# A change to a kernel

A Trainium2 kernel in raw Bass. Each change is traced through the code before it is run; then its result is given, and at the end why.

## The inputs

From the reference program:

~~~python
D_MODEL = 1024
BATCH = 1
SEQ = 512
DEPTH = 2
DEC_BATCH = 8
DEC_SEQ = 1
PAST_LEN = 512
PAGE_SIZE = 128
N_MIXERS = 2
N_HEADS = 16
HEAD_DIM = D_MODEL // N_HEADS
D_FF = 2816
CONV_WIDTH = 31
D_PLE = 256
Q_BLOCK = 128
RMS_EPS = 1e-6
LN_EPS = 1e-5
LOGIT_BIAS_INIT = -7.0
N_ATTN_LAYERS = (DEPTH + 1) // 2
N_CONV_LAYERS = DEPTH // 2
kernel_name = "stickbreaking_conformer_macaron_step"
~~~

The reference program's inputs, by name, type and shape:

~~~text
x_prompt: float32 [1, 512, 1024]
x_sample: float32 [8, 1, 1024]
cache_k: float32 [1, 40, 128, 16, 64]
cache_v: float32 [1, 40, 128, 16, 64]
state_conv: float32 [1, 8, 30, 1024]
page_table: int32 [8, 4]
p_prompt: float32 [2, 1, 512, 256]
p_sample: float32 [2, 8, 1, 256]
norm_ffn1: float32 [2, 1024]
ffn1_wg: float32 [2, 1024, 2816]
ffn1_wu: float32 [2, 1024, 2816]
ffn1_wd: float32 [2, 2816, 1024]
norm_mix: float32 [2, 1024]
attn_w_qkv: float32 [1, 1024, 3072]
attn_q_norm: float32 [1, 64]
attn_k_norm: float32 [1, 64]
attn_logit_bias: float32 [1, 16]
attn_w_o: float32 [1, 1024, 1024]
conv_w_in: float32 [1, 1024, 2048]
conv_w_dw: float32 [1, 31, 1024]
conv_b_dw: float32 [1, 1024]
conv_ln_g: float32 [1, 1024]
conv_ln_b: float32 [1, 1024]
conv_w_out: float32 [1, 1024, 1024]
norm_ffn2: float32 [2, 1024]
ffn2_wg: float32 [2, 1024, 2816]
ffn2_wu: float32 [2, 1024, 2816]
ffn2_wd: float32 [2, 2816, 1024]
norm_ple: float32 [2, 1024]
ple_w_gate: float32 [2, 1024, 1024]
ple_w_proj: float32 [2, 256, 1024]
~~~

## The kernel

This version passes the check below. Parts that the changes do not touch are left out, as marked.

~~~python
from contextlib import ExitStack
import concourse.bass as bass
from concourse import mybir
F32 = mybir.dt.float32
F32R = mybir.dt.float32r
BF16 = mybir.dt.bfloat16
I32 = mybir.dt.int32
ACT = mybir.ActivationFunctionType
ALU = mybir.AluOpType
AX = mybir.AxisListType
ds = bass.ds
P = 128
D = 1024
KD = D // P
FF = 2816
KF = FF // P
KH = KF // 2
TP = 512
NT = TP // P
NS = 8
T = TP + NS
HALF = T // 2
# ... lines 23 to 27 left out
TAPS = 31
PAD = TAPS - 1
GROUPS = 7
TAPS_PE = 4 * GROUPS
Q = 32
GW = TP + 4 * (GROUPS - 1)
# ... lines 34 to 42 left out
def build(nc, io):
    ctx = ExitStack()
    with ctx:
        def sb(name, shape, dt=F32):
            return ctx.enter_context(nc.sbuf_tensor(name, shape, dt))
        def sem(name):
            return ctx.enter_context(nc.semaphore(name))
# ... lines 50 to 55 left out
        square = sb("square", [P, 2, T])
# ... lines 57 to 60 left out
        s_up = sb("s_up", [P, T])
        s_act = sb("s_act", [P, T])
        s_prod = sb("s_prod", [P, T])
        p_tok = sb("p_tok", [P, NT, DP])
        ps_tok = sb("ps_tok", [NS, DP])
        ident = sb("ident", [P, P])
        ones = sb("ones", [P, P])
# ... lines 68 to 74 left out
        taps = sb("taps", [P, TAPS * KD])
        qk_gain = sb("qk_gain", [P, 2])
        bias = sb("bias", [P, NH])
        minus_bias = sb("minus_bias", [P, NH])
        eps = sb("eps", [P, 2])
        pages = sb("pages", [1, NS * PG], I32)
        def phase_memory(*specs):
            with ExitStack() as stack:
                return [stack.enter_context(nc.sbuf_tensor(n, s, d)) for n, s, d in specs]
        x_tok, xs_tok, vec_rows, tap_rows, not_before, taps_j = phase_memory(
# ... lines 85 to 91 stand in the diff
            ("kc", [P, PG, D], F32), ("vc", [P, PG, D], F32),
# ... lines 93 to 101 stand in the diff
                                  ("c_hi", [P, KD, T], F32R), ("c_lo", [P, KD, T], F32R))[len(conv_kept):]
        p_hi, p_lo, pp, out_tok, outs_tok = phase_memory(
            ("p_hi", [P, KP, T], F32R), ("p_lo", [P, KP, T], F32R), ("pp", [P, KD, T], F32),
            ("out_tok", [P, 2, NT, P], F32), ("outs_tok", [NS, D], F32))
        ps = ctx.enter_context(nc.psum_tensor("ps", [P, 4, 2, 512], F32))
        k_raw, v_f, qk_r = s_up, s_act, s_prod
        k_tok = log_ms[:, 0:TP].rearrange("p (n f) -> p n f", n=NT)
        v_tok = (s_gate[:, 0:TP].rearrange("p (n f) -> p n f", n=NT), sumsq[:, 0:TP].rearrange("p (n f) -> p n f", n=NT))
        kvs_tok = ps_tok[:, :].rearrange("p (c f) -> p c f", c=2)
        q_bc = p_tok[:, :, :].rearrange("p n f -> p (n f)")
        q_row = (square[0:NS, 1, 0:TP], sumsq[0:NS, 0:TP])
# ... lines 113 to 118 stand in the diff
        def halves(ap):
            return ap.rearrange("p (b n) -> p b n", b=2)
        def slot(s):
            return ps[:, s, :, 0:HALF]
        def flat(s, b=0):
            return ps[:, s, b, :]
        slab_in = [sem("slab_in0"), sem("slab_in1")]
        slab_hi = sem("slab_hi")
        slab_lo = sem("slab_lo")
        slab_used = sem("slab_used")
# ... lines 129 to 154 left out
        taps_rows_in = sem("taps_rows_in")
        g_rows_in = sem("g_rows_in")
        y_sum_ok = sem("y_sum_ok")
        d_sum_ok = sem("d_sum_ok")
        dev_ok = sem("dev_ok")
        mean_4_ok = sem("mean_4_ok")
        off_ok = sem("off_ok")
        tap4_in = sem("tap4_in")
        ident4_ok = sem("ident4_ok")
        at = {}
        slab = tile = norm = hid = xt = fn = 0
        for layer in range(2):
# ... lines 167 to 199 left out
        def load_slab(sp, n, j, src, kt):
            sp.wait_ge(slab_lo, n - 1)
            dst = w_raw[:, j, 0:kt * P].rearrange("p (k c) -> p k c", k=kt)
            sp.dma_start(dst, src).then_inc(slab_in[j], 16)
        def split_hi(act, n, half, j, cols=KD * P):
            act.wait_ge(slab_in[j], 16 * half + 16)
            act.wait_ge(slab_used, n - 1)
            act.activation(w_hi[:, j, 0:cols], w_raw[:, j, 0:cols], ACT.Copy).then_inc(slab_hi, 1)
        def split_lo(dve, n, j, cols=KD * P):
            dve.wait_ge(slab_hi, n + 1)
            dve.tensor_tensor(w_lo[:, j, 0:cols], w_raw[:, j, 0:cols], w_hi[:, j, 0:cols].bitcast(F32),
                              ALU.subtract).then_inc(slab_lo, 1)
        def products(pe, out, j, w0, kts, hi, lo, k0, first, last, wait_k=None, token_halves=(0, 1)):
# ... lines 213 to 222 left out
        def x_post_act(act, at_, layer, which, m, m2):
# ... lines 224 to 229 left out
            act.activation(square[:, m2, :], xm, ACT.Square).then_inc(sq_ok, 1)
        def x_post_dve(dve, at_, layer, which, m):
            dve.wait_ge(h_hi_ok, at_["xt"] + m + 1)
            dve.scalar_tensor_tensor(h_lo[:, ds(m, 1), :].rearrange("p a t -> p (a t)"),
                                     x[:, ds(m, 1), :].rearrange("p a t -> p (a t)"), gain_col(layer, which, m),
                                     h_hi[:, ds(m, 1), :].rearrange("p a t -> p (a t)").bitcast(F32),
                                     ALU.mult, ALU.subtract).then_inc(h_lo_ok, 1)
        def x_add_pool(pool, at_, m, m2, first=False):
            pool.wait_ge(sq_ok, at_["xt"] + m + 1)
            if first:
                if at_["norm"]:
                    pool.wait_ge(stat_mm, at_["norm"])
                pool.tensor_copy(sumsq[:, :], square[:, m2, :]).then_inc(acc_ok, 1)
            else:
                pool.wait_ge(acc_ok, at_["xt"] + m)
                pool.tensor_tensor(sumsq[:, :], sumsq[:, :], square[:, m2, :], ALU.add).then_inc(acc_ok, 1)
# ... lines 246 to 251 left out
        def stat_act(act, a):
            act.preload_act_table_set(LOG_EXP)
            act.wait_ge(stat_mm, a["norm"] + 1)
            act.activation(halves(log_ms[:, :]), slot(3), ACT.Ln, scale=1.0 / D, bias=eps[:, 0:1]).then_inc(log_ok, 1)
            act.wait_ge(log_ok, a["norm"] + 1)
            act.activation(rms[:, :], log_ms[:, :], ACT.Exp, scale=-0.5).then_inc(rms_ok, 1)
        def scaled(dve, out, s, n):
            dve.wait_ge(slab_used, n + 1)
            dve.tensor_tensor(halves(out), slot(s), halves(rms[:, :]), ALU.mult).then_inc(evac, 1)
        def add_to_x(dve, s, n, m, factor):
            dve.wait_ge(slab_used, n + 1)
            xm = x[:, ds(m, 1), :].rearrange("p a (b n) -> p (a b) n", b=2)
            dve.scalar_tensor_tensor(xm, slot(s), factor, xm, ALU.mult, ALU.add).then_inc(evac, 1)
# ... lines 265 to 278 left out
        def hidden_dve(dve, a, f):
            dve.wait_ge(act_fn, a["fn"] + f + 1)
            dve.wait_ge(evac, a["tile"] + 2 * f + 2)
            dve.tensor_tensor(s_prod[:, :], s_act[:, :], s_up[:, :], ALU.mult).then_inc(prod_ok, 1)
            dve.wait_ge(a_hi_ok, a["hid"] + f + 1)
            dve.tensor_tensor(a_lo[:, ds(f, 1), :].rearrange("p a t -> p (a t)"), s_prod[:, :],
                              a_hi[:, ds(f, 1), :].rearrange("p a t -> p (a t)").bitcast(F32),
                              ALU.subtract).then_inc(a_lo_ok, 1)
        def up_act(act, a, prev):
            n0 = a["slab"]
            for j in range(2) if prev else ():
                if n0:
                    split_hi(act, n0 + j, n0 // 2, j)
                elif j:
                    act.wait_ge(slab_in[j], 16)
                    act.activation(w_hi[:, j, 0:D], w_raw[:, j, 0:D], ACT.Copy).then_inc(slab_hi, 1)
# ... lines 295 to 307 left out
            n0, t0 = a["slab"], a["tile"]
# ... lines 309 to 325 left out
        def up_pe(pe, a):
            n0, t0 = a["slab"], a["tile"]
            def gate_or_up(f, c, s, wait_h=False, free=None):
# ... lines 329 to 331 left out
                ins = products(pe, slot(s), c, 0, range(KD), h_hi, h_lo, 0, True, True, wait_k)
                ins.then_inc(slab_used, 1)
# ... lines 334 to 346 left out
        def to_x_sp(sp, a, spt, w, loaded=0):
            n0 = a["slab"]
            with sp.Fori(loaded // 2, KD * spt // 2) as step:
                m = 2 // spt * step
                for j in range(2):
                    src = slab_src(w, m, j * KH, KH) if spt == 2 else slab_src(w, m + j)
# ... lines 353 to 406 left out
        def down_pe(pe, a, hidden):
            n0, t0 = a["slab"], a["tile"]
            with pe.Fori(0, KD // 2) as half:
                m = 2 * half
                for s in range(2):
                    pe.wait_ge(evac, t0 + m + s - 1)
                    for c in range(2):
                        pe.wait_ge(slab_lo, n0 + 2 * (m + s) + c + 1)
                        pe.wait_ge(a_lo_ok, hidden + KH * (c + 1))
                        products(pe, slot(s), c, 0, range(KH), a_hi, a_lo, c * KH, c == 0, c == 1).then_inc(slab_used, 1)
        L = at["load", 0]
        def load_sp(sp):
# ... lines 419 to 438 left out
            sp.dma_start(taps_rows[:, :], taps_j[:, :, :, :].rearrange("p j k i -> p (j k i)")).then_inc(taps_rows_in, 16)
# ... lines 440 to 442 left out
        def load_pool(pool):
            pool.memset(ident[:, :], 0.0).then_inc(const_set, 1)
# ... lines 445 to 461 left out
            pool.tensor_copy(ident_b[:, :], ident[:, :]).then_inc(const_ok, 1)
            pool.tensor_copy(before_b[:, :], not_before[:, :]).then_inc(const_ok, 1)
            pool.tensor_tensor(head_at[:, :], ident[:, 0:NH], ident[:, Q:Q + NH], ALU.add).then_inc(const_ok, 1)
            for n in (2, 3):
                pool.wait_ge(const_ok, 6 + n)
                pool.tensor_tensor(head_at[:, :], head_at[:, :], ident[:, n * Q:n * Q + NH], ALU.add).then_inc(const_ok, 1)
            pool.wait_ge(const_ok, 10)
            pool.wait_ge(vec_ok, 2)
            pool.tensor_copy(taps_j[:, :, :, :], taps[:, 0:TAPS_PE * KD].rearrange(
                "p (i j k) -> p j k i", i=GROUPS, j=4)).then_inc(taps_j_ok, 1)
        def load_pe(pe):
            pe.wait_ge(const_ok, 1)
            pe.wait_ge(first_in[0], 32)
            def turned(m):
# ... lines 476 to 479 left out
                pe.transpose(ps[:, m % 2, 1, 0:NS], xs_tok[:, m * P:(m + 1) * P], ident[0:NS, 0:NS]).then_inc(load_t, 1)
# ... lines 481 to 492 left out
            pe.matmul(ps[:, 2, 1, 0:NH], ones[0:1, :], bias[0:1, :], start=True, stop=True).then_inc(vec_t, 1)
        def load_dve(dve):
            def x_in(m):
                dve.wait_ge(load_t, m + 1)
                dve.tensor_copy(x[:, m, 0:TP], ps[:, m % 2, 0, :])
                dve.tensor_copy(x[:, m, TP:T], ps[:, m % 2, 1, 0:NS]).then_inc(evac, 1)
# ... lines 499 to 501 left out
            dve.tensor_copy(taps[:, :], ps[:, 2, 0, VECS:VECS + TAPS * KD]).then_inc(vec_ok, 1)
# ... lines 503 to 509 left out
            dve.tensor_scalar(minus_bias[:, :], ps[:, 2, 1, 0:NH], -1.0, None, ALU.mult).then_inc(vec_ok, 1)
# ... lines 511 to 598 left out
        TURNED = UNITS + 1
# ... lines 600 to 678 left out
            n0, t0 = M["slab"], M["tile"]
# ... lines 680 to 918 left out
        def attn_out_pe(pe):
# ... lines 920 to 924 left out
            for m in range(2):
                products(pe, slot(m), m, 0, range(KD), o_hi, o_lo, 0, True, True, None, (1,)).then_inc(slab_used, 1)
            with pe.Fori(1, KD // 2) as half:
                for j in range(2):
# ... lines 929 to 931 left out
                    products(pe, slot(j), j, 0, range(KD), o_hi, o_lo, 0, True, True).then_inc(slab_used, 1)
        def attn_act(act, prev):
            n0, t0 = M["slab"], M["tile"]
            def squares(m, src, c, t):
                act.wait_ge(evac, t + 1)
                act.activation(square[:, c, :], src[:, :], ACT.Square).then_inc(sq_qk, 1)
            def factor(m, s, dst):
# ... lines 939 to 941 left out
                act.activation(halves(log_ms[:, :]), slot(s), ACT.Ln, scale=1.0 / HD, bias=eps[:, 0:1]).then_inc(head_log, 1)
# ... lines 943 to 1013 left out
            def turned(hp, u):
# ... lines 1015 to 1017 left out
                src = bank(hp, TURNED + u).rearrange("p (s t) -> p s t", s=4)
# ... lines 1019 to 1021 left out
                else:
                    dst, src = a_t[:, :, 0:2, 0, :], src.rearrange("p (e s) t -> p e s t", e=2)
                act.activation(dst, src, ACT.Copy).then_inc(at_ok, 1)
# ... lines 1025 to 1100 left out
        def attn_dve(dve, prev_evac, prev_lo):
            n0, t0 = M["slab"], M["tile"]
            def normed(m, dst, src, factor, c):
                dve.wait_ge(head_r, m + 1)
                dve.scalar_tensor_tensor(dst, src[:, :], qk_gain[:, c:c + 1], factor[:, :],
                                         ALU.mult, ALU.mult).then_inc(qk_ok, 1)
# ... lines 1107 to 1149 left out
            def weights(hp, u):
# ... lines 1151 to 1153 left out
                dve.tensor_tensor(sg_p[:, u, 0:TP - 1], sg_p[:, u, 0:TP - 1], sg_m[:, n % 4, 1:TP],
                                  ALU.mult).then_inc(a_ok, 1)
            def page_scores(b, g):
                if on_gpsimd(b, g):
                    dve.wait_ge(kp_ok, kp_count(b, g))
                else:
                    dve.wait_ge(q_bc_in, 16 * b + 16)
                    dve.wait_ge(k_cache_in[g], 16 * b + 16)
                    dve.tensor_tensor(kc[:, g, :], kc[:, g, :], q_bc, ALU.mult).then_inc(kq_ok, 1)
# ... lines 1163 to 1166 left out
                dve.tensor_reduce(zs[:, b % 2, g, :], kc[:, g, :].rearrange("p (h d) -> p h d", d=HD),
                                  AX.X, ALU.add).then_inc(zs_ok, 1)
            def page_bias(b):
                z = zs[:, b % 2, :, :]
                dve.wait_ge(zs_ok, 5 * b + 4)
                dve.tensor_tensor(z, z, bias[:, :].unsqueeze(1).broadcast_to([P, PG, NH]), ALU.add).then_inc(zs_ok, 1)
            def page_sums(b):
# ... lines 1174 to 1176 left out
                dve.scalar_tensor_tensor(sps[:, :, :], zs[:, b % 2, :, :], 0.0, ls[:, :, :],
                                         ALU.max, ALU.add).then_inc(zw_ok, 1)
                dve.wait_ge(zw_ok, 4 * b + 1)
                dve.tensor_tensor(runs[:, 1, :], sps[:, 2, :], sps[:, 3, :], ALU.add).then_inc(zw_ok, 1)
                dve.tensor_copy(runs[:, 2, :], sps[:, 3, :])
                dve.wait_ge(zw_ok, 4 * b + 2)
                dve.tensor_tensor(runs[:, 0, :], runs[:, 1, :], sps[:, 1, :], ALU.add).then_inc(zw_ok, 1)
            def page_weights(b):
                z = zs[:, b % 2, :, :].rearrange("p g c -> p (g c)")
                dve.wait_ge(cs_mm, b + 1)
                dve.tensor_tensor(z, z, cs_ps, ALU.subtract).then_inc(zw_ok, 1)
            def sample_own(b):
# ... lines 1189 to 1191 left out
                for c in range(2):
                    dve.tensor_tensor(own_heads[c].rearrange("p j (h d) -> p j h d", d=HD),
# ... lines 1194 to 1196 left out
                                      ALU.mult).then_inc(sv_ok, 1)
            def sample_lo(b):
                dve.wait_ge(os_hi_ok, b + 1)
                dve.tensor_tensor(sample_at(o_lo, b), os_at(b), sample_at(o_hi, b).bitcast(F32),
                                  ALU.subtract).then_inc(os_lo_ok, 1)
# ... lines 1202 to 1205 left out
            def pair_lo(hp):
                dve.wait_ge(o_hi_ok, hp + 1)
                dve.tensor_tensor(o_lo[:, ds(hp, 1), 0:TP].rearrange("p a t -> p (a t)"), bank(hp, OUT),
                                  o_hi[:, ds(hp, 1), 0:TP].rearrange("p a t -> p (a t)").bitcast(F32),
                                  ALU.subtract).then_inc(o_lo_ok, 1)
# ... lines 1211 to 1257 left out
        def attn_pool(pool):
            pool.wait_ge(slab_used, M["slab"])
            pool.memset(aw[:, :, :, :], 0.0).then_inc(aw_set, 1)
            for b in range(NS):
# ... lines 1262 to 1266 left out
                for g in range(PG):
                    if on_gpsimd(b, g):
                        pool.wait_ge(k_cache_in[g], 16 * b + 16)
                        pool.tensor_tensor(kc[:, g, :], kc[:, g, :], q_bc, ALU.mult).then_inc(kp_ok, 1)
        C = at["mix", 1]
        state_in = sem("state_in")
        state_mm = sem("state_mm")
        state_ok = sem("state_ok")
# ... lines 1275 to 1280 stand in the diff
        sum_ok = sem("sum_ok")
        st_prod = sem("st_prod")
        ys_ok = sem("ys_ok")
        ln_mm = sem("ln_mm")
        yc_ok = sem("yc_ok")
        ysq_ok = sem("ysq_ok")
        var_ok = sem("var_ok")
        yn_ok = sem("yn_ok")
        c_fn = sem("c_fn")
        c_hi_ok = sem("c_hi_ok")
        c_lo_ok = sem("c_lo_ok")
        tail_mm = sem("tail_mm")
        tail_ok = sem("tail_ok")
        conv_out = sem("conv_out")
        early_mm = sem("early_mm")
        def conv_sp(sp):
            n0 = C["slab"]
            def both(k):
                for c in range(2):
                    src = io["conv_w_in"][0].rearrange("(k p) f -> p k f", p=P)[:, :, ds(c * D + k * P, P)]
                    load_slab(sp, n0 + 2 * k + c, c, src, KD)
            def shifted(k):
                sp.wait_ge(g_ok, 2 * k + 1)
                if k >= 2:
                    sp.wait_ge(taps_mm, k - 1)
                sp.dma_start(g_rows[k % 2], g_pad[:, k % 2, :]).then_inc(g_rows_in, 16)
                sp.wait_ge(g_rows_in, 16 * k + 16)
# ... lines 1308 to 1320 stand in the diff
            shifted(0)
            sp.wait_ge(state_in, 16)
            for b in range(NS // 2):
# ... lines 1324 to 1333 stand in the diff
            sp.dma_start(io["new_conv_prompt"][0, 0], cv_tok[0:PAD, :]).then_inc(conv_out, 16)
            sp.dma_start(io["new_conv_sample"][0, :, PAD - 1, :], cv_tok[PAD:, :]).then_inc(conv_out, 16)
        def conv_pe(pe):
            n0, t0 = C["slab"], C["tile"]
            def tile(k, c, wait_h=False):
                pe.wait_ge(slab_lo, n0 + 2 * k + c + 1)
                pe.wait_ge(evac, t0 + 2 * k + c - 1)
                wait_k = (lambda k: pe.wait_ge(h_lo_ok, C["xt"] - KD + k + 1)) if wait_h else None
# ... lines 1342 to 1348 stand in the diff
                    pe.wait_ge(y_ok, k - 1)
                for i in range(GROUPS):
                    for g in range(4):
# ... lines 1352 to 1361 stand in the diff
            tile(0, 1)
            tile(1, 0)
            pe.wait_ge(state_in, 16)
            R = 4 * PAD
            for s in range(2):
                if s:
                    pe.wait_ge(rms_ok, C["norm"] + 1)
                for k in range(s * 4, s * 4 + 4):
                    for a in range(2):
                        ins = pe.transpose(ps[:, 2 + s, k // 2 % 2, (k % 2) * 2 * R + a * R:(k % 2) * 2 * R + (a + 1) * R],
                                           st_rows[:, a, k * P:(k + 1) * P], ident[0:R, 0:R])
# ... lines 1373 to 1375 left out
            for k in range(2, KD):
                tile(k, 0)
                tile(k, 1)
                if k == 5:
                    pe.wait_ge(y_sum_ok, 4)
                    across(2, y_sum)
                taps_pe(k - 1)
            pe.wait_ge(g_ok, 2 * KD)
            pe.wait_ge(evac, t0 + 2 * KD)
# ... lines 1385 to 1396 stand in the diff
            for s in range(4):
                sp.wait_ge(slab_lo, CO["slab"] + s - 1)
                sp.dma_start(w_raw[:, s % 2, 0:D].rearrange("p (k c) -> p k c", k=2),
                             w.rearrange("(k p) f -> p k f", p=P)[:, 2 * s:2 * s + 2, 0:4 * P]).then_inc(slab_in[s % 2], 16)
            for m in range(4, KD):
                load_slab(sp, CO["slab"] + m, m % 2, slab_src(w, m), KD)
        def conv_out_pe(pe):
            n0, t0 = CO["slab"], CO["tile"]
            pe.wait_ge(tail_ok, 1)
            def add(s, kk, m):
                return products(pe, slot(m), s % 2, (kk * 4 + m) * P, range(1), c_hi, c_lo, 2 * s + kk,
                                s == 0 and kk == 0, s == 3 and kk == 1)
            for s in range(3):
                pe.wait_ge(slab_lo, n0 + s + 1)
                for kk in range(2):
                    pe.wait_ge(c_lo_ok, 2 * s + kk + 1)
                    for m in range(4):
                        ins = add(s, kk, m)
                ins.then_inc(slab_used, 1)
            pe.wait_ge(slab_lo, n0 + 4)
            pe.wait_ge(c_lo_ok, KD)
            for m in range(4):
                for kk in range(2):
                    ins = add(3, kk, m)
                ins.then_inc(early_mm if m < 3 else slab_used, 1)
            for m in range(4, KD):
                pe.wait_ge(slab_lo, n0 + m + 1)
                pe.wait_ge(evac, t0 + (m - 3 if m < 6 else m - 1))
                products(pe, slot(m % 2), m % 2, 0, range(KD), c_hi, c_lo, 0, True, True).then_inc(slab_used, 1)
# ... lines 1426 to 1439 left out
        def conv_out_dve(dve):
            n0 = CO["slab"]
            def add(m):
                if m < 3:
                    dve.wait_ge(early_mm, m + 1)
                else:
                    dve.wait_ge(slab_used, n0 + m + 1)
                s = m if m < 4 else m % 2
                xm = halves(x[:, m, :])
                dve.tensor_tensor(xm, slot(s), xm, ALU.add).then_inc(evac, 1)
# ... lines 1450 to 1465 left out
        def conv_act(act, prev):
# ... lines 1467 to 1477 left out
            def squared(k):
                act.wait_ge(dev_ok, k + 1)
                if k >= 2:
                    act.wait_ge(d_sum_ok, k - 1)
                act.activation(square[:, k % 2, :], dev[:, :], ACT.Square).then_inc(ysq_ok, 1)
# ... lines 1483 to 1490 left out
            for j in range(2):
                split_hi(act, CO["slab"] + j, CO["slab"] // 2, j)
            squared(KD - 1)
            act.wait_ge(tail_mm, 1)
            act.activation(cv_tok[:, :], ps[0:PAD + NS, 0, :, :].rearrange("p b t -> p (b t)"), ACT.Copy).then_inc(tail_ok, 1)
            act.preload_act_table_set(LOG_EXP)
            act.wait_ge(off_ok, 1)
            act.activation(s_act[:, :], dev[:, :], ACT.Square).then_inc(off_ok, 1)
# ... lines 1499 to 1506 left out
                act.wait_ge(c_fn, k + 1)
                act.activation(c_hi[:, k, :], y[:, k, :], ACT.Copy).then_inc(c_hi_ok, 1)
        def conv_dve(dve, prev_evac, prev_lo):
            n0, t0 = C["slab"], C["tile"]
            for j in range(2):
                prev_evac(j)
# ... lines 1513 to 1519 stand in the diff
                    dve.wait_ge(state_mm, s + 1)
                    for b in range(2):
                        ins = dve.tensor_copy(st[:, s * 4 + b * 2:s * 4 + b * 2 + 2, :, :],
# ... lines 1523 to 1528 stand in the diff
                dve.tensor_tensor(y[:, :, TP:T], y[:, :, TP:T], gains[:, 8 * KD:9 * KD].unsqueeze(2).broadcast_to(
                    [P, KD, NS]), ALU.add).then_inc(ys_ok, 1)
            def tap(w, k):
                return taps[:, w * KD + k:w * KD + k + 1]
            def gated(k):
                dve.wait_ge(act_fn, C["fn"] + k + 1)
                if k >= 2:
                    dve.wait_ge(g_rows_in, 16 * (k - 1))
                dve.tensor_tensor(g_pad[:, k % 2, PAD:PAD + TP], s_up[:, 0:TP], s_act[:, 0:TP], ALU.mult).then_inc(g_ok, 1)
                dve.tensor_tensor(g_last[:, k, :], s_up[:, TP - PAD:T], s_act[:, TP - PAD:T], ALU.mult).then_inc(g_ok, 1)
            def deviation(k):
                dve.wait_ge(mean_4_ok, 1)
                dve.wait_ge(y_ok, k + 1)
                if k:
                    dve.wait_ge(ysq_ok, k)
                dve.tensor_tensor(dev[:, :], y[:, k, :], mean_4[:, :], ALU.subtract).then_inc(dev_ok, 1)
            def own_taps(k):
                o0 = (TAPS - TAPS_PE) * k
                for i, w in enumerate(range(TAPS_PE, TAPS)):
                    acc = (own_a, own_b)[i % 2][:, k % 2, :]
                    src = g_pad[:, k % 2, w:w + TP]
                    if i < 2:
                        dve.wait_ge(g_ok, 2 * k + 1)
                        ins = dve.tensor_scalar(acc, src, tap(w, k), gains[:, 8 * KD + k:8 * KD + k + 1] if i == 0 else None,
# ... lines 1553 to 1557 left out
            def finish(k):
# ... lines 1559 to 1561 left out
                dve.tensor_tensor(own_b[:, k % 2, :], own_b[:, k % 2, :], ps[:, 3, k % 2, :], ALU.add).then_inc(sum_ok, 1)
# ... lines 1563 to 1567 left out
                dve.tensor_tensor(y[:, k, 0:TP], own_a[:, k % 2, :], own_b[:, k % 2, :], ALU.add).then_inc(y_ok, 1)
# ... lines 1569 to 1574 left out
            for k in range(1, KD):
# ... lines 1576 to 1587 left out
                if k == 5:
                    dve.wait_ge(ln_mm, 1)
                    dve.tensor_scalar(halves(mean_4[:, :]), slot(2), 2.0 / D, None, ALU.mult).then_inc(mean_4_ok, 1)
# ... lines 1591 to 1593 left out
            for j in range(2):
                split_lo(dve, CO["slab"] + j, j)
            finish(KD - 1)
            deviation(KD - 1)
            dve.wait_ge(ln_mm, 2)
            dve.wait_ge(ysq_ok, KD)
            dve.scalar_tensor_tensor(halves(dev[:, :]), slot(2), 1.0 / D, halves(mean_4[:, :]),
# ... lines 1601 to 1621 stand in the diff
        def conv_lo(dve, k):
# ... lines 1623 to 1637 stand in the diff
                if k == 0:
                    pool.wait_ge(stat_mm, C["norm"] + 1)
                    pool.tensor_copy(y_sum[:, :], y[:, 0, :]).then_inc(y_sum_ok, 1)
                else:
                    pool.wait_ge(y_sum_ok, k)
                    if k == 4:
                        pool.wait_ge(ln_mm, 1)
                    pool.tensor_tensor(y_sum[:, :], y_sum[:, :], y[:, k, :], ALU.add).then_inc(y_sum_ok, 1)
            def add_d(k):
                pool.wait_ge(ysq_ok, k + 1)
                if k == 0:
                    pool.wait_ge(rms_ok, C["norm"] + 1)
                    pool.tensor_copy(d_sum[:, :], square[:, 0, :]).then_inc(d_sum_ok, 1)
                else:
                    pool.wait_ge(d_sum_ok, k)
                    pool.tensor_tensor(d_sum[:, :], d_sum[:, :], square[:, k % 2, :], ALU.add).then_inc(d_sum_ok, 1)
            for k in range(5):
                add_y(k)
# ... lines 1656 to 1663 stand in the diff
        def ple_sp(sp, a, layer):
            n0 = a["slab"]
            for g in range(2):
                src = io["ple_w_proj"][layer].rearrange("(k p) f -> p k f", p=P)[:, :, g * 4 * P:(g + 1) * 4 * P]
                sp.wait_ge(slab_lo, n0 + g - 1)
                sp.dma_start(w_raw[:, g, 0:KP * 4 * P].rearrange("p (k c) -> p k c", k=KP), src).then_inc(slab_in[g], 16)
            with sp.Fori(0, KD // 2) as half:
# ... lines 1671 to 1680 left out
        def ple_pe(pe, a, layer):
            n0, t0 = a["slab"], a["tile"]
            pe.wait_ge(p_in, 32 * (layer + 1))
            for k in range(KP):
                for n in range(NT):
                    pe.transpose(ps[:, 2 + k, 0, n * P:(n + 1) * P], p_tok[:, n, k * P:(k + 1) * P], ident[:, :])
                pe.transpose(ps[:, 2 + k, 1, 0:NS], ps_tok[:, k * P:(k + 1) * P], ident[0:NS, 0:NS]).then_inc(p_t, 1)
            for m in range(KD):
# ... lines 1689 to 1700 left out
                ins.then_inc(slab_used if q == 3 else pp_mm, 1)
            def gate(m, s, wait_h=False):
                pe.wait_ge(slab_lo, n0 + 3 + m)
                pe.wait_ge(evac, t0 + KD + m - 1)
                wait_k = (lambda k: pe.wait_ge(h_lo_ok, at["down2", layer]["xt"] + k + 1)) if wait_h else None
                products(pe, slot(s), s, 0, range(KD), h_hi, h_lo, 0, True, True, wait_k).then_inc(slab_used, 1)
            def turned(m):
# ... lines 1708 to 1711 left out
                pe.transpose(ps[0:NS, 2 + m % 2, 1, 0:P], x[:, m, TP:T], ident[:, :]).then_inc(y_mm, 1)
# ... lines 1713 to 1727 left out
        def ple_act(act, a, layer, prev):
            n0 = a["slab"]
            split_hi(act, n0, n0 // 2, 0)
            for k in range(KP):
                act.wait_ge(p_t, KP * layer + k + 1)
                act.activation(p_hi[:, k, 0:TP], ps[:, 2 + k, 0, :], ACT.Copy).then_inc(p_hi_ok, 1)
                act.activation(p_hi[:, k, TP:T], ps[:, 2 + k, 1, 0:NS], ACT.Copy).then_inc(p_hi_ok, 1)
# ... lines 1735 to 1758 left out
            for m in range(KD):
                if m < KD - 2 or layer == 0 and m < KD - 1:
                    split_hi(act, n0 + 4 + m, n0 // 2 + 2 + m // 2, m % 2)
                if layer == 0 and m == KD - 1:
                    act.wait_ge(slab_used, n0 + 2 + KD)
# ... lines 1764 to 1777 left out
        def ple_dve(dve, a, layer, prev_evac, prev_lo):
            n0, t0 = a["slab"], a["tile"]
# ... lines 1780 to 1782 left out
            for k in range(KP):
                for c, (lo, hi, src) in enumerate(((p_lo[:, k, 0:TP], p_hi[:, k, 0:TP], ps[:, 2 + k, 0, :]),
                                                   (p_lo[:, k, TP:T], p_hi[:, k, TP:T], ps[:, 2 + k, 1, 0:NS]))):
                    dve.wait_ge(p_hi_ok, 2 * (KP * layer + k) + c + 1)
                    dve.tensor_tensor(lo, src, hi.bitcast(F32), ALU.subtract).then_inc(p_lo_ok, 1)
# ... lines 1788 to 1790 left out
            for m in range(KD):
                g, q = divmod(m, 4)
                dve.wait_ge(slab_used, n0 + g + 1) if q == 3 else dve.wait_ge(pp_mm, 6 * layer + 3 * g + q + 1)
                dve.tensor_copy(halves(pp[:, m, :]), slot(m % 2)).then_inc(evac, 1)
# ... lines 1795 to 1797 left out
            for m in range(KD):
# ... lines 1799 to 1805 left out
                dve.tensor_tensor(s_prod[:, :], s_act[:, :], pp[:, m, :], ALU.mult).then_inc(prod_x, 1)
                dve.wait_ge(prod_x, KD * layer + m + 1)
                dve.tensor_tensor(x[:, m, :], x[:, m, :], s_prod[:, :], ALU.add).then_inc(x_new, 1)
# ... lines 1809 to 1818 left out
        def _(sp):
            load_sp(sp)
            for layer in LAYERS:
                up_sp(sp, at["up1", layer], layer, io["ffn1_wg"], io["ffn1_wu"])
                to_x_sp(sp, at["down1", layer], 2, io["ffn1_wd"][layer])
                if layer == 0:
                    attn_sp(sp)
                    to_x_sp(sp, at["mixout", 0], 1, io["attn_w_o"][0], loaded=2)
# ... lines 1827 to 1835 left out
                up_sp(sp, at["up2", layer], layer, io["ffn2_wg"], io["ffn2_wu"])
                to_x_sp(sp, at["down2", layer], 2, io["ffn2_wd"][layer])
                ple_sp(sp, at["ple", layer], layer)
            sp.wait_ge(k_out, 32 * NP)
            sp.wait_ge(v_out, 32 * NP)
            sp.wait_ge(conv_out, 96)
            sp.wait_ge(y_out[0], 16 * (KD // 2 + 1))
            sp.wait_ge(y_out[1], 16 * (KD // 2))
        @block.gpsimd
        def _(pool):
# ... lines 1846 to 1851 stand in the diff
                    conv_sums_pool(pool)
                add_squares_pool(pool, at["mixout", layer])
                add_squares_pool(pool, at["down2", layer])
                if layer == 0:
                    ple_pool(pool, at["ple", 0])
        after = {}
        for layer in LAYERS:
            after["up1", layer] = after_up(at["up1", layer])
            after["up2", layer] = after_up(at["up2", layer])
            after["down1", layer] = after_to_x(at["down1", layer], 2, layer, 1, 0.5)
            after["mixout", layer] = after_to_x(at["mixout", layer], 1, layer, 2, 1.0)
            after["down2", layer] = after_to_x(at["down2", layer], 2, layer, 3, 0.5)
        load_act_part, load_lo_part = after_load()
        @block.scalar
        def _(act):
            load_act(act)
            for layer in LAYERS:
                up_act(act, at["up1", layer], load_act_part(act) if layer == 0 else None)
                to_x_act(act, at["down1", layer], 2, layer, 1, after["up1", layer][0](act))
# ... lines 1871 to 1918 left out
def kernel(**inputs):
# ... lines 1920 to 1925 left out
    for name in _INS:
        a = _np.ascontiguousarray(inputs[name])
        arrays[f"in_{name}"] = a
        io[name] = nc.dram_tensor(f"in_{name}", a.shape, _mybir.dt.from_np(a.dtype), kind="ExternalInput").ap()
    for name, shape in _OUTS:
        io[name] = nc.dram_tensor(f"out_{name}", shape, _mybir.dt.float32, kind="ExternalOutput").ap()
# ... lines 1932 to 1934 left out
~~~

## The check

Each version is built for the chip and then run in the instruction-level simulator with its race detector on. The run must end, and the outputs must be finite and agree with the reference within bounds. A version can fail by a data race, a semaphore race, a deadlock, NaN or inf, wrong values, a read of memory that it has not written, or a refusal by the build. The simulator fills memory that was never written with NaN and refuses most reads of bytes that still belong to an earlier tile.

## Change 1, to the kernel above

~~~diff
--- before.py
+++ after.py
@@ -85,7 +85,9 @@
             ("x_tok", [P, NT, D], F32), ("xs_tok", [NS, D], F32), ("vec_rows", [VECS, P], F32),
             ("tap_rows", [TAPS * KD // 2, 2, P], F32), ("not_before", [P, P], F32),
             ("taps_j", [P, 4, KD, GROUPS], F32))
-        a_hi, a_lo = phase_memory(("a_hi", [P, KF, T], F32R), ("a_lo", [P, KF, T], F32R))
+        a_hi, a_lo, tap4, ident4, diag_made = phase_memory(
+            ("a_hi", [P, KF, T], F32R), ("a_lo", [P, KF, T], F32R), ("tap4", [P, 4, KD, GROUPS], F32),
+            ("ident4", [P, Q], F32), ("diag_made", [P, 4, GROUPS, Q], F32))
         (o_hi, o_lo, k_f, sg_p, sg_m, a_t, kc, vc, zs, runs, aw) = phase_memory(
             ("o_hi", [P, KD, T], F32R), ("o_lo", [P, KD, T], F32R), ("k_f", [P, T], F32),
             ("sg_p", [P, UNITS, TP], F32), ("sg_m", [P, 4, TP], F32), ("a_t", [P, 2, 4, 3, P], F32),
@@ -93,9 +95,8 @@
             ("zs", [P, 2, PG, NH], F32), ("runs", [P, PG, NH], F32), ("aw", [P, 2, PG, Q], F32))
         q_all, = phase_memory(("q_all", [P, KD, T], F32))
         conv_kept = (("g_last", [P, KD, PAD + NS], F32), ("y", [P, KD, T], F32), ("cv_tok", [PAD + NS, D], F32))
-        g_last, y, cv_tok, ident4, mean_4, tap4, g_pad, g4, diag4, own_a, own_b, st_rows, st = phase_memory(
-            *conv_kept, ("ident4", [P, Q], F32), ("mean_4", [P, T], F32), ("tap4", [P, 4, KD, GROUPS], F32),
-            ("g_pad", [P, 2, PAD + TP], F32), ("g4", [P, 2, 4, GW], F32), ("diag4", [P, KD, 4, GROUPS, Q], F32),
+        g_last, y, cv_tok, mean_4, g_pad, g4, diag4, own_a, own_b, st_rows, st = phase_memory(
+            *conv_kept, ("mean_4", [P, T], F32), ("g_pad", [P, 2, PAD + TP], F32), ("g4", [P, 2, 4, GW], F32), ("diag4", [P, KD, 4, GROUPS, Q], F32),
             ("own_a", [P, 2, TP], F32), ("own_b", [P, 2, TP], F32),
             ("st_rows", [4 * PAD, 2, D], F32), ("st", [P, KD, NS, PAD], F32))
         c_hi, c_lo = phase_memory(*((f"conv_{n}", s, d) for n, s, d in conv_kept),
@@ -113,6 +114,7 @@
         own_heads = (w_raw[:, :, D:D + 2 * P], square[:, 1, 0:TP].rearrange("p (j f) -> p j f", j=2))
         ls, sps = (w_raw[:, j, D + 2 * P:D + 2 * P + PG * NH].rearrange("p (g c) -> p g c", g=PG) for j in range(2))
         taps_rows = nc.dram_tensor("taps_rows", (P, 4 * KD * GROUPS), F32, kind="Internal").ap()
+        diag_rows = nc.dram_tensor("diag_rows", (KD, P, 4 * GROUPS * Q), F32, kind="Internal").ap()
         g_rows = nc.dram_tensor("g_rows", (2, P, PAD + TP), F32, kind="Internal").ap()
         y_sum, d_sum, dev = sumsq, log_ms, s_prod
         q_rows = nc.dram_tensor("q_rows", (NS, D), F32, kind="Internal").ap()
@@ -1275,6 +1277,8 @@
         g_ok = sem("g_ok")
         g4_in = [sem("g4_in0"), sem("g4_in1")]
         diag4_ok = sem("diag4_ok")
+        diag_rows_in = sem("diag_rows_in")
+        diag4_in = [sem(f"diag4_in{k}") for k in range(KD)]
         taps_mm = sem("taps_mm")
         own_ok = sem("own_ok")
         y_ok = sem("y_ok")
@@ -1308,13 +1312,14 @@
                 for j in range(4):
                     sp.dma_start(g4[j * Q:(j + 1) * Q, k % 2, :, :],
                                  g_rows[k % 2].rearrange("(g c) t -> c g t", g=4)[:, :, j:j + GW]).then_inc(g4_in[k % 2], 16)
+            def diag_back(k):
+                sp.dma_start(diag4[:, k, :, :, :].rearrange("p g i c -> p (g i c)"), diag_rows[k]).then_inc(diag4_in[k], 16)
             both(0)
             both(1)
             sp.wait_ge(slab_used, n0)
-            sp.wait_ge(taps_rows_in, 16)
-            for j in range(4):
-                sp.dma_start(tap4[j * Q:(j + 1) * Q, :, :, :].rearrange("p g k i -> p g (k i)"),
-                             taps_rows.rearrange("(g c) (j r) -> j c g r", g=4, j=4)[j]).then_inc(tap4_in, 16)
+            sp.wait_ge(diag_rows_in, 16 * KD)
+            diag_back(0)
+            diag_back(1)
             sp.dma_start(st_rows[:, :, :], io["state_conv"][0].rearrange("(a b) w f -> a (b w) f", a=2).rearrange(
                 "a r f -> r a f")).then_inc(state_in, 16)
             both(2)
@@ -1324,10 +1329,13 @@
                 rows = st_rows[b * PAD + 1:(b + 1) * PAD, :, :]
                 out = io["new_conv_sample"][0].rearrange("(a b) w f -> b w a f", a=2)
                 both(b + 3)
+                diag_back(b + 2)
                 sp.dma_start(out[b, 0:PAD - 1, :, :], rows).then_inc(conv_out, 16)
                 shifted(b + 1)
             both(KD - 1)
             for k in range(KD - 3, KD):
+                if k < KD - 1:
+                    diag_back(k + 1)
                 shifted(k)
         def conv_tail_sp(sp):
             sp.wait_ge(tail_ok, 1)
@@ -1342,7 +1350,7 @@
                 products(pe, slot(c), c, 0, range(KD), h_hi, h_lo, 0, True, True, wait_k).then_inc(slab_used, 1)
             def taps_pe(k):
                 pe.wait_ge(g4_in[k % 2], 64 * (k // 2 + 1))
-                pe.wait_ge(diag4_ok, k + 1)
+                pe.wait_ge(diag4_in[k], 16)
                 if k < 2:
                     pe.wait_ge(state_ok, 3)
                 else:
@@ -1352,10 +1360,11 @@
                         ins = pe.matmul(ps[g * Q:(g + 1) * Q, 3, k % 2, :], diag4[:, k, g, i, :],
                                         g4[:, k % 2, g, 4 * i:4 * i + TP], start=i == 0, stop=i == GROUPS - 1)
                 ins.then_inc(taps_mm, 1)
-            def across(s, src):
+            def across(s, src, first=True, last=True):
                 for b in range(2):
-                    ins = pe.matmul(slot(s)[:, b, :], ones[:, :], src[:, b * HALF:(b + 1) * HALF], start=True, stop=True)
-                ins.then_inc(ln_mm, 1)
+                    ins = pe.matmul(slot(s)[:, b, :], ones[:, :], src[:, b * HALF:(b + 1) * HALF], start=first, stop=last)
+                if last:
+                    ins.then_inc(ln_mm, 1)
             tile(0, 0, True)
             pe.wait_ge(evac, t0)
             stat_pe(pe, C)
@@ -1385,12 +1394,16 @@
             for k in range(KD):
                 ins = pe.transpose(ps[0:PAD + NS, 0, k // 4, k % 4 * P:(k % 4 + 1) * P], g_last[:, k, :], ident[:, :])
             ins.then_inc(tail_mm, 1)
+            pe.wait_ge(mean_4_ok, 1)
+            pe.wait_ge(y_sum_ok, KD - 1)
+            across(2, y_sum, True, False)
             taps_pe(KD - 1)
-            pe.wait_ge(mean_4_ok, 1)
-            pe.wait_ge(y_sum_ok, KD)
-            across(2, y_sum)
-            pe.wait_ge(d_sum_ok, KD)
-            across(1, d_sum)
+            pe.wait_ge(d_sum_ok, KD - 1)
+            across(1, d_sum, True, False)
+            pe.wait_ge(y_ok, KD)
+            across(2, y[:, KD - 1, :], False, True)
+            pe.wait_ge(ysq_ok, KD)
+            across(1, square[:, (KD - 1) % 2, :], False, True)
         CO = at["mixout", 1]
         def conv_out_sp(sp):
             w = io["conv_w_out"][0]
@@ -1513,7 +1526,6 @@
                 split_lo(dve, n0 + j, j)
                 prev_lo(j)
             dve.memset(g_pad[:, :, 0:PAD], 0.0).then_inc(state_ok, 1)
-            dve.tensor_reduce(ident4[:, :], ident[:, :].rearrange("p (g c) -> p c g", g=4), AX.X, ALU.add).then_inc(ident4_ok, 1)
             dve.wait_ge(rms_ok, C["norm"] + 1)
             def state():
                 for s in range(2):
@@ -1523,6 +1535,10 @@
                                               ps[:, 2 + s, b, 0:2 * NS * PAD].rearrange("p (k b w) -> p k b w", k=2, b=NS))
                     ins.then_inc(state_ok, 1)
             def state_sum():
+                dve.wait_ge(state_ok, 3)
+                dve.tensor_tensor(st[:, :, :, :], st[:, :, :, :],
+                                  taps[:, 0:PAD * KD].rearrange("p (w k) -> p k w", k=KD).unsqueeze(2).broadcast_to(
+                                      [P, KD, NS, PAD]), ALU.mult).then_inc(st_prod, 1)
                 dve.wait_ge(st_prod, 1)
                 dve.tensor_reduce(y[:, :, TP:T], st[:, :, :, :], AX.X, ALU.add).then_inc(ys_ok, 1)
                 dve.wait_ge(ys_ok, 1)
@@ -1601,21 +1617,29 @@
                                      ALU.mult, ALU.subtract).then_inc(off_ok, 1)
             def centred(k):
                 dve.wait_ge(dev_ok, k + 1)
-                dve.wait_ge(y_sum_ok, k + 1)
-                yk = halves(y[:, k, :])
-                dve.scalar_tensor_tensor(yk, slot(2), 1.0 / D, yk, ALU.mult, ALU.subtract).then_inc(yc_ok, 1)
-            centred(0)
-            centred(1)
+                if k < KD - 1:
+                    dve.wait_ge(y_sum_ok, k + 1)
+                if k < 5:
+                    yk = halves(y[:, k, :])
+                    dve.scalar_tensor_tensor(yk, slot(2), 1.0 / D, yk, ALU.mult, ALU.subtract).then_inc(yc_ok, 1)
+                else:
+                    dve.wait_ge(mean_4_ok, 2)
+                    dve.tensor_tensor(y[:, k, :], mean_4[:, :], y[:, k, :], ALU.subtract).then_inc(yc_ok, 1)
+            for k in range(3):
+                centred(k)
             dve.wait_ge(ln_mm, 3)
             dve.wait_ge(off_ok, 2)
             dve.scalar_tensor_tensor(halves(s_gate[:, :]), slot(1), 1.0 / D, halves(s_act[:, :]),
                                      ALU.mult, ALU.subtract).then_inc(off_ok, 1)
-            for k in range(2, KD):
-                centred(k)
+            dve.tensor_scalar(halves(mean_4[:, :]), slot(2), 1.0 / D, None, ALU.mult).then_inc(mean_4_ok, 1)
+            centred(3)
+            centred(4)
             dve.wait_ge(var_ok, 2)
             for k in range(KD):
                 dve.wait_ge(yc_ok, k + 1)
                 dve.scalar_tensor_tensor(y[:, k, :], y[:, k, :], -1.0, s_up[:, :], ALU.mult, ALU.mult).then_inc(yn_ok, 1)
+                if 0 < k < 4:
+                    centred(k + 4)
                 if k:
                     conv_lo(dve, k - 1)
             conv_lo(dve, KD - 1)
@@ -1623,15 +1647,28 @@
             dve.wait_ge(c_hi_ok, k + 1)
             dve.tensor_tensor(c_lo[:, k, :], y[:, k, :], c_hi[:, k, :].bitcast(F32), ALU.subtract).then_inc(c_lo_ok, 1)
         def conv_pool(pool):
-            pool.wait_ge(state_ok, 3)
-            pool.tensor_tensor(st[:, :, :, :], st[:, :, :, :],
-                               taps[:, 0:PAD * KD].rearrange("p (w k) -> p k w", k=KD).unsqueeze(2).broadcast_to(
-                                   [P, KD, NS, PAD]), ALU.mult).then_inc(st_prod, 1)
+            pass
+        def diags_pool(pool):
+            n0 = at["up1", 1]["slab"]
+            pool.wait_ge(slab_used, n0)
+            pool.wait_ge(taps_rows_in, 16)
+            for j in range(4):
+                pool.dma_start(tap4[j * Q:(j + 1) * Q, :, :, :].rearrange("p g k i -> p g (k i)"),
+                               taps_rows.rearrange("(g c) (j r) -> j c g r", g=4, j=4)[j]).then_inc(tap4_in, 16)
+            pool.tensor_tensor(ident4[:, :], ident[:, 0:Q], ident[:, Q:2 * Q], ALU.add).then_inc(ident4_ok, 1)
+            for g in (2, 3):
+                pool.wait_ge(ident4_ok, g - 1)
+                pool.tensor_tensor(ident4[:, :], ident4[:, :], ident[:, g * Q:(g + 1) * Q], ALU.add).then_inc(ident4_ok, 1)
+            pool.wait_ge(ident4_ok, 3)
             pool.wait_ge(tap4_in, 64)
-            pool.wait_ge(ident4_ok, 1)
             for k in range(KD):
-                pool.tensor_tensor(diag4[:, k, :, :, :], ident4[:, :].unsqueeze(1).unsqueeze(1).broadcast_to([P, 4, GROUPS, Q]),
+                pool.wait_ge(slab_used, n0 + 4 * k + 4)
+                if k:
+                    pool.wait_ge(diag_rows_in, 16 * k)
+                pool.tensor_tensor(diag_made[:, :, :, :], ident4[:, :].unsqueeze(1).unsqueeze(1).broadcast_to([P, 4, GROUPS, Q]),
                                    tap4[:, :, k, :].unsqueeze(3).broadcast_to([P, 4, GROUPS, Q]), ALU.mult).then_inc(diag4_ok, 1)
+                pool.wait_ge(diag4_ok, k + 1)
+                pool.dma_start(diag_rows[k], diag_made[:, :, :, :].rearrange("p g i c -> p (g i c)")).then_inc(diag_rows_in, 16)
         def conv_sums_pool(pool):
             def add_y(k):
                 pool.wait_ge(y_ok, k + 1)
@@ -1656,8 +1693,8 @@
             for k in range(5, KD):
                 for d in DEVS[k]:
                     add_d(d)
-                add_y(k)
-            add_d(KD - 1)
+                if k < KD - 1:
+                    add_y(k)
         y_mm = sem("y_mm")
         y_tok = sem("y_tok")
         y_out = [sem("y_out0"), sem("y_out1")]
@@ -1846,6 +1883,8 @@
             load_pool(pool)
             add_squares_pool(pool, L)
             for layer in LAYERS:
+                if layer == 1:
+                    diags_pool(pool)
                 add_squares_pool(pool, at["down1", layer])
                 (attn_pool, conv_pool)[layer](pool)
                 if layer == 1:
~~~

### Trace

**Step 1. The hunks, in order.**
- Memory, phase `a_hi, a_lo`: gains `tap4`, `ident4`, `diag_made`.
- Memory, conv phase: loses `ident4` and `tap4`, so `mean_4` directly follows `conv_kept`.
- DRAM: `diag_rows` (KD, P, 896).
- Semaphores: `diag_rows_in` and eight `diag4_in`.
- `conv_sp`: the `tap4` loads leave; `diag_back(k)` reloads `diag4[:, k]`.
- `conv_pe`: `taps_pe` waits on `diag4_in[k]`; `across` takes start/stop flags; the two last statistics are split into two accumulating parts in slots 2 and 1.
- `conv_dve`: the `ident4` reduce leaves; the `st` product arrives; `centred` is split and reordered; `mean_4` is rewritten.
- Pool: `conv_pool` is empty, `diags_pool` is new, `add_y(7)` and `add_d(7)` leave.
- Main pool program: `diags_pool` runs at the head of layer 1.

**Step 2. Space and layout, in bytes per partition from the phase base.** `a_hi` and `a_lo` take 22·520·4 = 45760 each, ending at 91520. `tap4` takes 896 (to 92416), `ident4` 128 (to 92544), `diag_made` 3584 (to 96128).
The conv phase is now `g_last` 1216, `y` 16640 (to 17856), `cv_tok` 4096 (to 21952), `mean_4` 2080 (to 24032), `g_pad` (to 28368), `g4` (28384 to 45536), `diag4` (to 74208), `own_a`/`own_b` (to 82400), `st_rows` (to 90592), and `st` (to 98272). Previously that phase was 99296, so its peak shrinks, and the first phase stays below it.

**Step 3. Do the new tiles collide with `st`?** Yes in address: 91520–96128 lies inside `st`. In time, SP executes `sp.wait_ge(diag_rows_in, 16 * KD)` before loading `st_rows`. PE waits `state_in` 16 before its transposes, and DVE waits `state_mm` before writing `st`. All eight stores from `diag_made` have landed by then, and the pool's reads of `tap4` and `ident4` precede them.

**Step 4. `diags_pool`.** It waits `slab_used` n0 of up1[1], so PE work of layer 0 is behind it. Four loads give `tap4_in` 64. For `ident4`, the first add gives 1, g=2 waits 1, g=3 waits 2, then the wait is 3, so all four blocks are summed.
For `diag_made`: k=0 waits n0+4 and stores after `diag4_ok` 1. k=3 waits n0+16 and `diag_rows_in` 48, which three stores make exactly. k=7 waits n0+32 and 112. The up phase has 44 slabs (22 gate and 22 up), so n0+32 arrives without the pool. SBUF operands and plain F32 DMAs are legal on this engine.

**Step 5. Are all `diag4` rows reloaded before use?** `diag_back` runs for 0 and 1 ahead, for 2..5 in the loop b=0..3, and for 6 and 7 in the last loop with k=5,6. Each precedes `shifted(k)`. PE waits 16 on a private semaphore for each row. The destination overlaps `a_hi`/`a_lo`, whose PE readers are covered by `sp.wait_ge(slab_used, n0)`.

**Step 6. The state product on DVE.** It waits `state_ok` 3, raised by DVE's own memset and two copies. The old pool product needed the same count before `state_sum` could proceed, so `state()` comes first. The reduce waits `st_prod` 1. The access patterns have three free dims, as they had on the pool, and both inputs begin at partition 0.

**Step 7. Split accumulation.** Does an intervening start clear the open group? `across(2, y_sum, True, False)` opens both banks of slot 2. `taps_pe(7)` writes slot 3 bank 1, and `across(1, ...)` writes slot 1. The Trainium skill's PSUM page limits the clearing by a first matmul to its own 2 KiB bank on the written quadrants, so slot 2 keeps its bits. The closing parts add `y[:, 7, :]` after `y_ok` 8 and `square[:, 1, :]` after `ysq_ok` 8. `ln_mm` reaches 2 and 3 in issue order. The pool now stops at `y_sum_ok` 7 and `d_sum_ok` 7, matching the waits; `squared(7)` needs only 6.

**Step 8. `centred` and `mean_4`.** DVE runs `centred(0..2)`, then after `ln_mm` 3 rewrites `mean_4` from slot 2 (`mean_4_ok` 2), then `centred(3)` and `centred(4)`. Slots 5, 6 and 7 come later: `if 0 < k < 4: centred(k + 4)`, reading `mean_4` by
`dve.tensor_tensor(y[:, k, :], mean_4[:, :], y[:, k, :], ALU.subtract)`.
The rewritten `mean_4` must therefore survive into trips 1, 2 and 3 of the normalising loop. Does another name own those bytes by then?

`c_hi` and `c_lo` come from a `phase_memory` that begins with copies of `conv_kept`. Those copies again end at 21952, so `c_hi[:, 0, :]` occupies 21952 to 24032: exactly `mean_4`. In the earlier layout `mean_4` sat 128 bytes further and overlapped `c_hi` as well, but its last printed read was the deviation offset before `ln_mm` 3, well before any `c_hi` write. The new reads extend its life.

**Step 9. The loop by hand.** Trip 0: DVE writes `y[:, 0, :]` and raises `yn_ok` to 1. ACT's consumer ends with `act.wait_ge(c_fn, k + 1)` and `act.activation(c_hi[:, k, :], y[:, k, :], ACT.Copy)`; its preceding lines are left out.
Trip 1: DVE normalises `y[:, 1, :]`, then `centred(5)` reads `mean_4`, and only afterwards `conv_lo(dve, 0)` waits `c_hi_ok` 1. No printed line makes ACT's write of `c_hi[:, 0, :]` wait for `centred(5)`: the `yc_ok` 6 it raises is awaited only by DVE in the printed code, and `c_fn` 1 concerns element 0. The read and the write are on separate engines, over the same 2080 bytes, unordered.

**Step 10. Could a hidden ACT wait save it?** Trip 1 leaves `conv_lo(0)` having waited for `c_hi[:, 0, :]` to be written. Trip 2's `centred(6)` comes after that in DVE order, so it must read activation output in place of the mean. Trip 3's `centred(7)` does the same. An ACT wait covering all three reads would block `conv_lo(0)` for ever. No hidden wait makes this order correct; one for `centred(5)` alone would, on a chip, leave finite wrong values in y 6 and 7.

**Step 11. Remaining places.** `c_lo` and later `c_hi` rows cover `g_pad`, `g4` and `diag4`, whose PE reads precede `ln_mm` 3. The second `mean_4_ok` increment follows PE's wait for 1 through `ln_mm`. No further fault appears there. The full semaphore total cannot be formed from the printed lines.

**Step 12. Weighing.** The overlap of `mean_4` with `c_hi[:, 0, :]` is fixed by the layout. The first encounter is the unordered pair `centred(5)` on DVE and the `c_hi` copy on ACT, which a race detector should report before outputs are compared. On a chip, wrong values from `centred(6)` and `centred(7)` are the consequence behind it. The forecast is a data race.

Verdict before the run: it fails with a data race (chance of passing: 4 in 100).

### Result

The version failed with a data race.

~~~text
RaceCondition: Single-core race (core 0)
WRITE(c_hi) without proper synchronization with prior op READ(mean_4) which is DVE instruction #1033, but this WRITE is only synchronized with DVE instructions through #1031.
Prior Instruction I-5807 : DVE TensorTensor wait:S[mean_4_ok]>=2 out=[dt.float32@y_set+2600:[[4160, 128], [1, 520]]] in=[dt.float32@mean_4_set:[[520, 128], [1, 520]], dt.float32@y_set+2600:[[4160, 128], [1, 520]]] op=AluOpType.subtract  update:S[yc_ok]++1
Current Instruction I-3522 : ACT Activation wait:S[c_fn]>=1 out=[dt.float32r@c_hi_set:[[4160, 128], [1, 520]]] in=[dt.float32@y_set:[[4160, 128], [1, 520]], 0, 1, 0] func=ActivationFunctionType.Copy  update:S[c_hi_ok]++1
~~~

## Trying a fix

Steps 8 to 10 found this fault. READ #1033 is `centred(5)`, at `y_set+2600` with `mean_4_ok` 2; the ACT WRITE is `c_hi[:, 0, :]`, synchronized only through DVE #1031. A wait would block `conv_lo(0)`, so `mean_4` needs bytes outside `c_hi` and `c_lo`.

~~~diff
--- before.py
+++ after.py
@@ -96,7 +96,7 @@
         q_all, = phase_memory(("q_all", [P, KD, T], F32))
         conv_kept = (("g_last", [P, KD, PAD + NS], F32), ("y", [P, KD, T], F32), ("cv_tok", [PAD + NS, D], F32))
-        g_last, y, cv_tok, mean_4, g_pad, g4, diag4, own_a, own_b, st_rows, st = phase_memory(
-            *conv_kept, ("mean_4", [P, T], F32), ("g_pad", [P, 2, PAD + TP], F32), ("g4", [P, 2, 4, GW], F32), ("diag4", [P, KD, 4, GROUPS, Q], F32),
-            ("own_a", [P, 2, TP], F32), ("own_b", [P, 2, TP], F32),
+        g_last, y, cv_tok, g_pad, g4, diag4, own_a, own_b, mean_4, st_rows, st = phase_memory(
+            *conv_kept, ("g_pad", [P, 2, PAD + TP], F32), ("g4", [P, 2, 4, GW], F32), ("diag4", [P, KD, 4, GROUPS, Q], F32),
+            ("own_a", [P, 2, TP], F32), ("own_b", [P, 2, TP], F32), ("mean_4", [P, T], F32),
             ("st_rows", [4 * PAD, 2, D], F32), ("st", [P, KD, NS, PAD], F32))
         c_hi, c_lo = phase_memory(*((f"conv_{n}", s, d) for n, s, d in conv_kept),
~~~

`c_hi` and `c_lo` end at 55232 bytes, while `mean_4` now takes 80320 to 82400, so all three late reads keep the mean. `st_rows`, `st` and the 98272-byte peak stay put. `g_pad`, `g4`, `diag4` and the own sums move 2080 bytes down; their readers finish before `ln_mm` 3, and `slab_used` covers the older `a_lo` reads. A fault hidden behind the first race remains possible, but the printed order supports a pass. Chance of passing: 88 in 100.

The patched version passed the check.

The run confirms that no race remains and that values agree; it was not run on a chip. The patch cures the fault: it moves bytes, adds no wait, and gives up neither overlap nor any part of the change. The cause's "A wait would block `conv_lo(0)`" is too wide: that holds for a wait covering `centred(6)` or `centred(7)`, while one for `centred(5)` alone would not block. No other place to mend shows.

## Why change 1 failed

The deciding rule comes from the code's layout: a later phase's name owns the same bytes, and its first write, on another engine, must wait for the last read under the old name. Before the change the last printed read of `mean_4` was the deviation offset, which raised `off_ok` to 1, and ACT waited for that.

A chip would go wrong too (not run): the last two late reads follow `conv_lo(dve, 0)`. The Trainium skill's overview page also calls unsynchronised access a real hazard.

The trace in hindsight. The forecast was right. Step 8 decided it by adding up the phase offsets, and step 9 by running trip 1. The recounted layout (21952, 24032, 98272, 99296, 91520 to 96128) holds.

Step 11 is false in "`g_pad`, `g4` and `diag4`, whose PE reads precede `ln_mm` 3": no printed PE instruction reads `g_pad`; its readers are the SP store to `g_rows` and DVE's `own_taps`. They too come before `ln_mm` 3.

Steps 9 and 10 met left-out ACT lines; the message confirms that no wait covers `centred(5)`. Step 10's wrong values for 6 and 7 follow from DVE order but were not run. The patched version lacks them, since `mean_4` lies past the end of `c_lo`. It keeps the other places, so the split accumulation and the diagonals pass in the simulator.

To carry over. When a change extends a buffer's last read inside overlaid phase memory, add up the byte offsets and check which name of the next phase owns those bytes, and whether the first write to those bytes is ordered after the new read.
